# A change to a kernel

A Trainium2 kernel in raw Bass. Each change is traced through the code before it is run; then its result is given, and at the end why.

## The inputs

From the reference program:

~~~python
D_MODEL = 1024
BATCH = 1
SEQ = 512
DEPTH = 1
M_HEADS = 4
M_HEAD_DIM = 128
M_WIDTH = M_HEADS * M_HEAD_DIM
CONV_W = 4
CHUNK = 128
A_HEADS = 8
A_HEAD_DIM = 64
A_WIDTH = A_HEADS * A_HEAD_DIM
DIL_PATTERNS = ((128, 1), (512, 4), (2048, 16))
N_BUCKETS = 32
MAX_DISTANCE = 2048
MIX_WIDTH = M_WIDTH + A_WIDTH
IN_SIZES = (M_WIDTH, M_WIDTH, M_WIDTH, M_HEADS, M_HEADS, A_WIDTH, A_WIDTH, A_WIDTH)
IN_COLS = 3 * M_WIDTH + 2 * M_HEADS + 3 * A_WIDTH
PEER_HEADS = 8
N_KEYS = 128
N_EXPERTS = N_KEYS * N_KEYS
PEER_QDIM = 256
PEER_TOPK = 16
PEER_BLOCK = 128
EPS = 1e-6
DEPTH_2 = 2
CTX_LEN = 256
GRID_W = 64
N_MIXERS = 3
HEAD_DIM = 64
N_HEADS = D_MODEL // HEAD_DIM
N_KV_HEADS = max(1, N_HEADS // 4)
NA_WIN_H = 8
NA_WIN_W = 16
NA_QCOLS = 16
NA_KCOLS = NA_QCOLS + NA_WIN_W
SWA_RADIUS = 128
Q_BLOCK = 128
ROPE_THETA = 10000.0
D_FF = ((8 * D_MODEL // 3 + 127) // 128) * 128
CONV_W_2 = 3
RMS_EPS = 1e-6
NEG_INF = -1e30
N_LAYERS_NA = (DEPTH_2 + N_MIXERS - 1) // N_MIXERS
def setup_inputs(seed=0):
    out = dict(first_inputs(seed))
    for name, value in second_inputs(seed + 1).items():
        if name != "x":
            out[name + "_2"] = value
    return out
def setup_inputs(seed=0):
    import zlib
    import numpy as np
    out = dict(_drawn_inputs(seed))
    spreads = {}
    factors = {'norm1_g': 3.17,
     'conv_b': 4.444,
     'ig_b': 64.0,
     'mh_norm_g': 7.935,
     'skip_m': 8.0,
     'qn_g': 8.0,
     'kn_g': 8.0,
     'norm2_g': 8.0,
     'w_query': 4.022,
     'sub_keys1': 4.097,
     'sub_keys2': 4.085,
     'expert_u': 4.453,
     'expert_v': 4.028,
     'g_attn_2': 8.0,
     'g_ffn_2': 7.183,
     'na_g_q_2': 8.0,
     'na_g_k_2': 8.0,
     'na_rpb_2': 6.71,
     'swa_g_q_2': 8.0,
     'swa_g_k_2': 21.662,
     'swa_sink_2': 8.0,
     'ffn_conv_b_2': 7.74}
    for name, (base, spread) in spreads.items():
        noise = np.random.default_rng([zlib.crc32(name.encode()), seed]).standard_normal(out[name].shape)
        drawn = base * np.exp(spread * noise) if base else spread * noise
        out[name] = jnp.asarray(drawn.astype(out[name].dtype))
    for name, factor in factors.items():
        out[name] = (out[name] * factor).astype(out[name].dtype)
    return out
~~~

## The kernel

This version passes the check below. Parts that the changes do not touch are left out, as marked.

~~~python
import numpy as np
import concourse.bass as bass
from concourse import mybir
F32 = mybir.dt.float32
U32 = mybir.dt.uint32
FR = mybir.dt.float32r
ALU = mybir.AluOpType
ACT = mybir.ActivationFunctionType
AX_X = mybir.AxisListType.X
P = 128
BANK = 512
D = 1024
KD = D // P
SEQ = 512
CTX = 256
TOK = SEQ + CTX
TILES = SEQ // P
ALL_TILES = TOK // P
EPS = 1e-6
NEG = -1e30
RING = 4
M_HEADS = 4
CHUNKS = SEQ // P
UNITS = CHUNKS * M_HEADS
DIL_HEADS = 8
HEAD = 64
N_BUCKETS = 32
PEER_HEADS = 8
TOPK = 16
N_KEYS = 128
PICKS = PEER_HEADS * TOPK
NA_HEADS = 16
KV_HEADS = 4
GRID_W = 64
ROWS = SEQ // GRID_W
RPB_H = 15
# ... lines 37 to 39 left out
RADIUS = 128
# ... lines 41 to 45 left out
    na_gq=1, na_gk=1, swa_gq=1, swa_gk=1, sink=NA_HEADS,
# ... lines 47 to 50 left out
    out, at = {}, 0
# ... lines 52 to 59 left out
PICKS_AT = 8560
H_HIGH = 10240
BIG = H_HIGH + KD * TOK
H_LOW = 47064
FREE = BIG + 3 * KD * TOK
class Chain:
    def __init__(self, sem):
        self.sem, self.n = sem, 0
# ... lines 68 to 71 left out
    def restart(self, eng):
        eng.sem_clear(self.sem)
        self.n = 0
class Signal:
    def __init__(self, sem):
        self.sem, self.base = sem, 0
    def at(self, n):
        return n + self.base
class Core:
    def __init__(self, nc):
        self.nc = nc
        self.names = 0
        self.signals = {}
        self.psum = nc.alloc_psum_tensor("psum", [P, 8, BANK], F32)
        self.dve = Chain(nc.alloc_semaphore("vector_done"))
        self.act = Chain(nc.alloc_semaphore("scalar_done"))
        self.weights_in = [Signal(nc.alloc_semaphore(f"weights_in{r}")) for r in range(RING)]
        self.product_done = Signal(nc.alloc_semaphore("product_done"))
        self.bank_read = Signal(nc.alloc_semaphore("bank_read"))
        self.xT = self.place("xT", 0, KD, TOK)
        self.params = self.place("params", 6144, N_PARAMS)
        self.consts = self.place("consts", 6144 + 704, N_CONSTS)
        self.modT = self.place("modT", 8304, LAYERS * MODS, 2)
        self.gain = self.place("gain", 8512, 2, KD)
        self.h_high = self.place("h_high", H_HIGH, KD, TOK, dtype=FR)
        self.h_low = self.place("h_low", H_LOW, KD, TOK, dtype=FR)
        self.w_high, self.w_low, self.x_high, self.x_low = (self.shared(s) for s in ("w_high", "w_low", "x_high", "x_low"))
    def place(self, name, at, *shape, dtype=F32, rows=P):
        n = int(np.prod(shape))
        assert at + n <= SBUF_FLOATS, (name, at + n, SBUF_FLOATS)
        return self.nc.alloc_sbuf_tensor_at(name, [rows, *shape], dtype, offset=SBUF_START + 4 * at)
    def sem(self, name):
        return self.nc.alloc_semaphore(name)
    def shared(self, name):
        if name not in self.signals:
            self.signals[name] = Signal(self.nc.alloc_semaphore(name))
        return self.signals[name]
    def par(self, name, i=0, n=1):
        return self.params[:, bass.ds(i + PARAMS[name][0], n)]
    def const(self, name, rows=P):
        at, n = CONSTS[name]
        return self.consts[0:rows, at:at + n]
PIECES = ((0, SEQ), (SEQ, CTX))
def stage_load(k, t):
    loaded = k.sem("loaded")
# ... lines 117 to 125 left out
    nc.tensor.matmul(bank, w_high, x_high, start=first, stop=False)
    nc.tensor.matmul(bank, w_high, x_low, start=False, stop=False)
    return nc.tensor.matmul(bank, w_low, x_high, start=False, stop=last)
def product(k, block, w, n_chunks, k_chunks, pieces, high, low, at, epilogue, scalar=None, full=None, norm=None, parts=1,
            split_at=None, side=None):
# ... lines 131 to 138 left out
    per = RING // parts
    passes = n_chunks // per
# ... lines 141 to 250 left out
MOD_RING = 4
class Modulation:
    def __init__(self, k, t, jobs, cond_at, at, small_at=None):
        small_at = at + MOD_RING * D if small_at is None else small_at
        self.k, self.nc, self.jobs, self.w, self.c = k, k.nc, jobs, t["w_mod"], t["cond"]
        k.names += 1
        self.cond = k.place(f"mod_cond{k.names}", cond_at, 2, D)
        self.ring = [k.place(f"mod_w{k.names}_{r}", at + r * D, D) for r in range(MOD_RING)]
        self.products = k.place(f"mod_products{k.names}", small_at, D, dtype=mybir.dt.bfloat16)
        self.sums = k.place(f"mod_sums{k.names}", small_at + D // 2, len(jobs), 2)
        self.w_in = [k.shared(f"mod_w_in{r}") for r in range(MOD_RING)]
        self.cond_in, self.cond_ready, self.used = (k.shared("mod_" + x) for x in ("cond_in", "cond_ready", "used"))
    def block(self, i, it, r):
        first, step, _ = self.jobs[i]
# ... lines 265 to 282 left out
        for i, (_, _, conds) in enumerate(self.jobs):
# ... lines 284 to 309 left out
    def __init__(self, k, pieces, gain, shift=None, first=None):
        self.k, self.nc, self.pieces, self.gain, self.shift, self.first = k, k.nc, pieces, gain, shift, first
        k.names += 1
        self.width = sum(n for _, n in pieces)
        self.sq = k.place(f"norm_sq{k.names}", BIG, KD, TOK)
        self.h = k.place(f"norm_h{k.names}", BIG, KD, TOK)
        self.v, self.y, self.u = (k.place(f"norm_{x}{k.names}", BIG + (KD + i) * TOK, TOK) for i, x in enumerate("vyu"))
        self.sq_ready, self.pair_ready, self.sum_ready, self.v_ready, self.y_ready, self.h_ready = (
            k.shared(f"norm_{x}") for x in ("sq_ready", "pair_ready", "sum_ready", "v_ready", "y_ready", "h_ready"))
# ... lines 319 to 326 left out
        nc.scalar.activation(y, y, ACT.Exp, scale=-0.5).then_inc(self.y_ready.sem, 1)
# ... lines 328 to 352 left out
        for i, (t0, n) in enumerate(pieces):
# ... lines 354 to 436 left out
    def __init__(self, k):
        self.pT = k.place("projT", BIG, 16, SEQ)
        self.vm = k.place("vm", 24576, CHUNKS, BANK)
        self.va = k.place("va", 26624, CHUNKS, BANK)
        self.gates = k.place("gates", 28672, CHUNKS, 2 * M_HEADS)
        self.cT = k.place("convT", 28800, M_HEADS, SEQ)
        self.w_qk = k.place("w_qk", 30848, 2, M_HEADS, P)
        self.qT = k.place("m_qT", 31872, M_HEADS, SEQ)
        self.kT = k.place("m_kT", 33920, M_HEADS, SEQ)
        self.k_rows = k.place("m_k_rows", 35968, CHUNKS, M_HEADS, P)
        self.mixT = k.place("mixT", H_HIGH, KD, SEQ)
M_SCALE = P ** -0.5
# ... lines 449 to 451 left out
        k.sem(s) for s in ("w_qk_in", "conv_done", "c_ready", "qk_summed", "qk_taken", "k_rows_summed"))
# ... lines 453 to 496 left out
def stage_mlstm(k, t, f):
    nc = k.nc
    V = k.dve
# ... lines 500 to 508 left out
    lf, li, b, g, inter, mt, iw, den, wts, bl = (col(i) for i in range(10))
    bcast = k.place("m_bcast", small + 10 * UNITS, 4, UNITS)
    line = k.place("m_line", small + 14 * UNITS, 6, UNITS, rows=1)
# ... lines 512 to 526 left out
    with nc.Block() as block:
# ... lines 528 to 650 left out
        def _(pe):
# ... lines 652 to 656 left out
            nc.tensor.matmul(ps[0:UNITS, 2, 0:P], li[:, :], k.const("ident"), start=True, stop=True).then_inc(cum_summed, 1)
            pe.wait_ge(ml_ready, 1)
            nc.tensor.matmul(ps[0:1, 3, UNITS:2 * UNITS], mlT[:, :], k.const("ident", UNITS)[:, 0:UNITS], start=True, stop=True).then_inc(ml_turned, 1)
# ... lines 660 to 675 left out
            mm.then_inc(scored, 1)
# ... lines 677 to 679 left out
                mm = nc.tensor.transpose(flat4(0)[:, u, :], dm[:, u, :], k.const("ident"))
            mm.then_inc(turned, 1)
            pe.wait_ge(sdT_ready, 1)
            for n in range(CHUNKS):
                if n:
                    pe.wait_ge(num_taken, n)
                for h in range(M_HEADS):
                    o = slice((h % 2) * W1, (h % 2 + 1) * W1)
                    mm = nc.tensor.matmul(ps[:, 4 + h // 2, o], sdT[:, n * M_HEADS + h, :], v_aug[:, n * M_HEADS + h, :], start=True, stop=True)
                    if n:
                        mm = nc.tensor.matmul(ps[:, 6 + h // 2, o], f.qT[:, h, n * P:(n + 1) * P], state[:, n - 1, h, :], start=True, stop=True)
                mm.then_inc(num_summed, 1)
            pe.wait_ge(h_ready, 1)
            for h in range(M_HEADS):
                for n in range(CHUNKS):
# ... lines 695 to 701 stand in the diff
    n_sq = 2
    sq = k.place(f"{name}_sq", at, n_sq, TOK)
    spread = k.place(f"{name}_spread", at + n_sq * TOK, H // 2, P, dtype=FR, rows=H)
    v, y, u = (k.place(f"{name}_{x}", at + n_sq * TOK + H // 2 * P + i * TOK, TOK, rows=H) for i, x in enumerate(("v", "y", "u")))
    spread_in = k.place(f"{name}_spread_in", at + n_sq * TOK + H // 2 * P, H // 2, P, rows=H)
    y_high, y_low = (k.place(f"{name}_y_{x}", small_at + i * TOK, TOK, dtype=FR, rows=H) for i, x in enumerate(("high", "low")))
    counts = dict(spread_loaded=16, spread_ready=1, squared=n_jobs, summed=n_jobs, v_ready=1, y_ready=1, y_split=1, y_rounded=1, y_spread=n_jobs, scaled=n_jobs)
    sig = {x: k.shared("head_norm_" + x) for x in counts}
    wait = lambda eng, x, n: eng.wait_ge(sig[x].sem, sig[x].at(n))
# ... lines 711 to 713 left out
    bank = lambda j, i, n: k.psum[:, 2 + 2 * (j % 3) + i, 0:n]
    with k.nc.Block() as block:
# ... lines 716 to 740 left out
        def _(pe):
            if table:
                table.tensor(pe)
            for j, (_, pieces, _) in enumerate(jobs):
                wait(pe, "squared", j + 1)
                for i, (t0, n) in enumerate(pieces):
                    with_piece = [m for m, job in enumerate(jobs) if len(job[1]) > i]
                    mm = nc.tensor.matmul(k.psum[0:H, i, 0:n], sum_of(j), sq[:, j % n_sq, t0:t0 + n], start=(j == with_piece[0]), stop=(j == with_piece[-1]))
                mm.then_inc(sig["summed"].sem, 1)
            wait(pe, "spread_ready", 1)
            wait(pe, "y_split", 2)
            for j, (_, pieces, _) in enumerate(jobs):
                if j >= 3:
                    wait(pe, "scaled", j - 2)
                for i, (t0, n) in enumerate(pieces):
                    nc.tensor.matmul(bank(j, i, n), spread[:, j, :], y_high[:, t0:t0 + n], start=True, stop=False)
                    mm = nc.tensor.matmul(bank(j, i, n), spread[:, j, :], y_low[:, t0:t0 + n], start=False, stop=True)
# ... lines 758 to 763 stand in the diff
            wait(dve, "spread_ready", 1)
            for i, (t0, n) in enumerate(widest):
                ins = nc.vector.tensor_scalar(v[:, t0:t0 + n], k.psum[0:H, i, 0:n], 1.0 / HEAD, EPS, ALU.mult, ALU.add)
            ins.then_inc(sig["v_ready"].sem, 1)
            wait(dve, "y_ready", 1)
            newton(k, dve, y[:, 0:width], v[:, 0:width], u[:, 0:width])
            dve.sem_inc(sig["y_rounded"].sem, 1)
            wait(dve, "y_split", 1)
            nc.vector.tensor_tensor(y_low[:, 0:width], y[:, 0:width], y_high[:, 0:width].bitcast(F32), ALU.subtract).then_inc(sig["y_split"].sem, 1)
            for j, (x, pieces, gain) in enumerate(jobs):
# ... lines 774 to 777 left out
                ins.then_inc(sig["scaled"].sem, 1)
# ... lines 779 to 783 left out
class DilatedTable:
    LENGTH = SEQ + P
    def __init__(self, k, t, tab, at):
        self.k, self.nc, self.t, self.tab = k, k.nc, t, tab
        z = self.LENGTH
        self.rel = k.place("rel_bias", at, DIL_HEADS, rows=N_BUCKETS + 1)
        self.spread = k.place("rel_spread", at + 16, DIL_HEADS, P, rows=N_BUCKETS + 1)
        self.hot = k.place("bucket_hot", at + 16 + DIL_HEADS * P, z, rows=N_BUCKETS + 1)
        self.line = k.place("bias_line", at + 16 + DIL_HEADS * P + z, DIL_HEADS, z)
        self.tables_in, self.spread_ready, self.line_summed, self.line_ready, self.skew_out, self.skew_in = (k.sem("dil_" + s) for s in (
            "tables_in", "spread_ready", "line_summed", "line_ready", "skew_out", "skew_in"))
        self.skew = self.nc.dram_tensor("skew", (DIL_HEADS, P, z), F32)
        self.steps = [(h, z0, n, 6 + i) for h in range(DIL_HEADS) for i, (z0, n) in enumerate(((0, SEQ), (SEQ, P)))]
    def load(self, sp):
# ... lines 798 to 804 left out
        for h in range(DIL_HEADS):
            back = bass.AP(self.skew, h * P * z + P - 1, [[z - 1, P], [1, SEQ]])
            sp.dma_start(self.tab[:, h, :], back).then_inc(self.skew_in, 16)
        sp.wait_ge(self.skew_in, 16 * DIL_HEADS)
    def gpsimd(self, pool):
        pass
    def tensor(self, pe):
        pe.wait_ge(self.spread_ready, 1)
        for j, (h, z0, n, bank) in enumerate(self.steps):
            if j >= 2:
                pe.wait_ge(self.line_ready, j - 1)
            self.nc.tensor.matmul(self.k.psum[:, bank, 0:n], self.spread[:, h, :], self.hot[:, z0:z0 + n], start=True, stop=True
                                  ).then_inc(self.line_summed, 1)
        pe.wait_ge(self.line_ready, len(self.steps))
    def vector_first(self, dve):
        k, nc = self.k, self.nc
        dve.wait_ge(self.tables_in, 32)
        k.dve(dve, nc.vector.memset(self.spread[N_BUCKETS:N_BUCKETS + 1, :, :], 1.0))
        nc.vector.tensor_copy(self.spread[0:N_BUCKETS, :, :], self.rel[0:N_BUCKETS, :].unsqueeze(2).to_broadcast([N_BUCKETS, DIL_HEADS, P])
# ... lines 824 to 992 stand in the diff
            x = k.xT[:, bass.ds(it * per + r, 1), t0:t0 + n].rearrange("p o y -> p (o y)")
            k.nc.vector.scalar_tensor_tensor(x, bank, gate(it * per + r, i), x, ALU.mult, ALU.add).then_inc(k.bank_read.sem, 1)
    return epilogue
def copy_to(k, place, pieces):
    def epilogue(dve, it, r, banks):
        for i, bank in enumerate(banks):
            k.nc.vector.tensor_copy(place(it, r, i), bank).then_inc(k.bank_read.sem, 1)
    return epilogue
def one(buf, c, t0, n):
    return buf[:, bass.ds(c, 1), t0:t0 + n].rearrange("p o y -> p (o y)")
LATENT = ((0, SEQ),)
# ... lines 1004 to 1012 left out
        for (place, at), (_, end) in zip(targets, targets[1:]):
# ... lines 1014 to 1026 left out
    def __init__(self, k):
        self.qT = k.place("peer_qT", BIG, 2 * PEER_HEADS, SEQ)
        self.picks = k.place("picks", PICKS_AT, 3, SEQ)
        self.gelu = k.nc.dram_tensor("gelu_dram", (N_KEYS, N_KEYS, SEQ), F32).ap()
        self.gates = k.nc.dram_tensor("gates_dram", (SEQ // GATE_TOK, N_KEYS, N_KEYS, GATE_TOK), F32).ap()
GATE_TOK = 64
EIGHT = range(8)
FIND_CHUNKS, GATE_CHUNKS, LAST_CHUNKS = 14, 16, 8
# ... lines 1035 to 1037 left out
    V = k.dve
    H2 = 2 * PEER_HEADS
    at = BIG
# ... lines 1041 to 1046 left out
    keys = take("keys", H2, N_KEYS)
    qs = take("qs", H2, P)
    rest = take("rest", N_KEYS)
# ... lines 1050 to 1060 left out
    at = max(at, BIG + 2 * N_KEYS * GATE_TOK)
# ... lines 1062 to 1076 left out
     hot_ready, summed, taken) = (
# ... lines 1078 to 1085 left out
    half = GATE_CHUNKS // 2
# ... lines 1087 to 1170 left out
                    mm = nc.tensor.transpose(k.psum[:, 4, i * P:(i + 1) * P], out[i][:, :], k.const("ident"))
# ... lines 1172 to 1296 left out
    pair, quads = 2, 4
    at = BIG
# ... lines 1299 to 1400 left out
    def __init__(self, k, i):
        self.qk = k.place(f"qk{i}", BIG, 2 * KD, TOK)
        self.q = self.qk[:, 0:KD, :]
        self.key = self.qk[:, KD:2 * KD, :]
        self.v = k.place(f"v_rows{i}", BIG + 2 * KD * TOK, ALL_TILES, D)
def mod_col(k, layer, which, c, piece):
    return k.modT[:, bass.ds(c + (layer * MODS + which * KD), 1), piece]
def modulated_norm(k, layer, name, first, pieces):
    def gains(dve):
        j = layer * MODS + (first + 1) * KD
        for i in range(len(pieces)):
            k.dve(dve, k.nc.vector.scalar_tensor_tensor(k.gain[:, i, :], k.modT[:, j:j + KD, i], 1.0, k.par(name, layer * KD, KD), ALU.add, ALU.mult))
# ... lines 1413 to 1434 stand in the diff
        pass
# ... lines 1436 to 1447 stand in the diff
    with k.nc.Block() as block:
        product(k, block, t["na_qk"], 2 * KD, KD, both, k.h_high, k.h_low, FREE,
                copy_to(k, lambda it, r, i: one(b.qk, it * RING + r, *both[i]), both), norm=modulated_norm(k, layer, "g_attn", 0, both),
# ... lines 1451 to 1482 stand in the diff
                side=Modulation(k, t, ((MODS + 4 * KD, 2, 1), (MODS + 4 * KD + 1, 2, 1)), BIG + 2 * KD * TOK, BIG + 2 * KD * TOK + 2 * D, 43008))
def split_of_q(k, name, layer):
    return k.place(f"{name}_o_high", H_HIGH, KD, TOK, dtype=FR), k.place(f"{name}_o_low", BIG, KD, TOK, dtype=FR)
def stage_rope(k, t, jobs, at):
    nc = k.nc
    rope = k.place("rope", at, 2, SEQ)
    part = k.place("rope_part", at + 2 * SEQ, 2, SEQ)
    rope_in, swapped, turned = (k.sem("rope_" + s) for s in ("in", "swapped", "turned"))
    with nc.Block() as block:
# ... lines 1492 to 1495 left out
        def _(pe):
            for j, x in enumerate(jobs):
                if j >= 8:
                    pe.wait_ge(turned, j - 7)
                nc.tensor.matmul(k.psum[:, j % 8, :], k.const("swap"), x, start=True, stop=True).then_inc(swapped, 1)
        @block.vector
        def _(dve):
            dve.wait_ge(rope_in, 16)
            for j, x in enumerate(jobs):
# ... lines 1505 to 1507 left out
                nc.vector.tensor_tensor(x, x, part[:, j % 2, :], ALU.add).then_inc(turned, 1)
def swa_layer(k, t, layer):
    b = Layer(k, layer)
    both = PIECES
    with k.nc.Block() as block:
        product(k, block, t["swa_q"], KD, KD, LATENT, k.h_high, k.h_low, FREE, copy_to(k, lambda it, r, i: one(b.q, it * RING + r, 0, SEQ), LATENT),
                norm=modulated_norm(k, layer, "g_attn", 0, both))
    with k.nc.Block() as block:
        product(k, block, t["swa_k"], KV_HEADS, KD, both, k.h_high, k.h_low, FREE, copy_to(k, lambda it, r, i: one(b.key, it * RING + r, *both[i]), both))
# ... lines 1517 to 1556 stand in the diff
def conv_ffn(k, t, layer, pieces):
    nc = k.nc
    act_T = k.place(f"ffn_act{layer}", BIG, FF_CHUNKS, TOK)
    at = BIG + FF_CHUNKS * TOK
# ... lines 1561 to 1564 left out
    def epilogue(dve, it, r, banks):
        pair, gate = r // 2, r % 2
# ... lines 1567 to 1569 left out
        for (t0, n), bank in zip(pieces, banks):
            k.dve(dve, nc.vector.tensor_scalar(o[:, t0:t0 + n], bank, tap(1), k.par("ffn_b", j), ALU.mult, ALU.add))
        for (t0, n), bank in zip(pieces, banks):
            k.dve(dve, nc.vector.scalar_tensor_tensor(o[:, t0 + 1:t0 + n], bank[:, 0:n - 1], tap(0), o[:, t0 + 1:t0 + n], ALU.mult, ALU.add))
        for (t0, n), bank in zip(pieces, banks):
# ... lines 1575 to 1593 left out
def stage_store(k, out):
    stored = k.sem("stored")
    with k.nc.Block() as block:
        @block.sync
        def _(sp):
            sp.dma_start(out, k.xT[:, :, 0:SEQ]).then_inc(stored, 16)
            sp.wait_ge(stored, 16)
# ... lines 1601 to 1606 left out
    conv_ffn(k, t, 0, PIECES)
    swa_layer(k, t, 1)
    conv_ffn(k, t, 1, LATENT)
    stage_store(k, out)
# ... lines 1611 to 1617 stand in the diff
    parts = dict(
# ... lines 1619 to 1625 stand in the diff
    dist = SEQ - 1 - np.arange(SEQ + P)
    exact = N_BUCKETS // 2
    ratio = np.log(np.maximum(dist, 1).astype(f) / f(exact)) / np.log(2048 / exact)
    large = np.minimum(exact + (ratio * (N_BUCKETS - exact)).astype(np.int32), N_BUCKETS - 1)
# ... lines 1630 to 1646 left out
        kk, n = w.shape
        return cc(w.reshape(kk // P, P, n // P, P).transpose(2, 1, 0, 3)).reshape(n // P, P, -1)
    def blocks(w, width):
        kk, n = w.shape
# ... lines 1651 to 1660 left out
    at = 3 * mw + 2 * M_HEADS
    qa, ka, va = (w_in[:, at + i * aw:at + (i + 1) * aw] for i in range(3))
# ... lines 1663 to 1665 left out
    na = a["na_w_qkv_2"][0]
# ... lines 1667 to 1674 left out
        na_gq=np.tile(a["na_g_q_2"][0], 2)[:, None], na_gk=np.tile(a["na_g_k_2"][0], 2)[:, None],
        swa_gq=np.tile(a["swa_g_q_2"][0], 2)[:, None], swa_gk=np.tile(a["swa_g_k_2"][0], 2)[:, None],
        sink=rows(a["swa_sink_2"][0]),
# ... lines 1678 to 1687 left out
        keys=cc(np.stack([a["sub_keys1"][0], a["sub_keys2"][0]]).transpose(3, 1, 0, 2)).reshape(P, -1),
# ... lines 1689 to 1707 left out
~~~

## The check

Each version is built for the chip and then run in the instruction-level simulator with its race detector on. The run must end, and the outputs must be finite and agree with the reference within bounds. A version can fail by a data race, a semaphore race, a deadlock, NaN or inf, wrong values, a read of memory that it has not written, or a refusal by the build. The simulator fills memory that was never written with NaN and refuses most reads of bytes that still belong to an earlier tile.

## Change 1, to the kernel above

~~~diff
--- before.py
+++ after.py
@@ -695,7 +695,7 @@
                     mm = nc.tensor.transpose(ps[:, h, n * P:(n + 1) * P], num[:, n * M_HEADS + h, 0:P], k.const("ident"))
                 mm.then_inc(h_turned, 1)
 HEADS_AT_ONCE = 32
-def stage_head_norm(k, t, name, jobs, at, small_at, table=None):
+def stage_head_norm(k, t, name, jobs, at, small_at, table=None, queries=None):
     nc = k.nc
     H = HEADS_AT_ONCE
     n_jobs = len(jobs)
@@ -758,6 +758,7 @@
                 mm.then_inc(sig["y_spread"].sem, 1)
         @block.vector
         def _(dve):
+            negate_scale(k, dve, queries)
             if table:
                 table.vector_first(dve)
             wait(dve, "summed", n_jobs)
@@ -824,169 +825,175 @@
                               ).then_inc(self.spread_ready, 1)
         for j, (h, z0, n, bank) in enumerate(self.steps):
             dve.wait_ge(self.line_summed, j + 1)
-            nc.vector.tensor_copy(self.line[:, h, z0:z0 + n], k.psum[:, bank, 0:n]).then_inc(self.line_ready, 1)
+            nc.vector.tensor_scalar(self.line[:, h, z0:z0 + n], k.psum[:, bank, 0:n], -1.0, None, ALU.mult).then_inc(self.line_ready, 1)
     def vector_last(self, dve):
         pass
-def stage_attention(k, name, groups, units, stages, out, at, stat_at, sink=None):
+class Pair:
+    def __init__(self, q, keys, bias, values, out, opens=0, stores=(), sinks=None, heads_masked=0):
+        self.q, self.keys, self.bias, self.values, self.out = q, keys, bias, values, out
+        self.opens, self.stores, self.sinks, self.heads_masked = opens, stores, sinks, heads_masked
+        self.counts = [n for _, n in keys[0]]
+        self.n_keys = sum(self.counts)
+        self.n_columns = self.n_keys + (sinks is not None)
+        self.tiles = self.n_keys // P
+def stage_attention(k, name, pairs, at, stat_at, sink=None, table=None):
     nc = k.nc
     V = k.dve
-    units = [units(s) for s in range(2)]
-    n_group = len(units[0])
-    n_units = 2 * n_group
-    units = units[0] + units[1]
-    n_sc = 3 if n_units % 3 == 0 else 4
+    n_sc = 4
     sc = k.place(f"{name}_scores", at, n_sc, TOK)
     pT = k.place(f"{name}_probsT", at + n_sc * TOK, 2, TOK)
-    stat = k.place(f"{name}_stat", stat_at, 2 * n_sc)
-    staged, scored, reduced, exped, normed, turned, copied, summed, stored = (k.shared(f"attention_{s}") for s in (
-        "staged", "scored", "reduced", "exped", "normed", "turned", "copied", "summed", "stored"))
-    passes = groups // 2
-    n_stages = len(stages(0, 0))
-    n_out = len(out(0))
-    scale = HEAD ** -0.5
-    unit = lambda u: units[u % n_units]
-    keys = lambda u: sum(n for _, n in unit(u)[1])
-    nm = lambda b: stat[:, b:b + 1]
-    den = lambda b: stat[:, n_sc + b:n_sc + b + 1]
-    columns = lambda u: keys(u) + (sink is not None)
-    def all_passes(eng, run):
-        if passes > 1:
-            with eng.Fori(0, passes - 1) as it:
-                run(it, False)
-        run(passes - 1, True)
+    stat = k.place(f"{name}_stat", stat_at, 2 * n_sc + NA_HEADS)
+    scored, reduced, exped, inverted, normed, turned, copied, summed, stored = (k.shared(f"attention_{s}") for s in (
+        "scored", "reduced", "exped", "inverted", "normed", "turned", "copied", "summed", "stored"))
+    n = len(pairs)
+    buf = lambda w, half: 2 * (w % 2) + half
+    least = lambda w, half: stat[:, buf(w, half):buf(w, half) + 1]
+    den = lambda w, half: stat[:, n_sc + buf(w, half):n_sc + buf(w, half) + 1]
+    negated_sink = lambda head: stat[:, 2 * n_sc + head:2 * n_sc + head + 1]
+    bank = lambda half, part, m: k.psum[:, 2 * half + part, 0:m]
+    probs = lambda w, half, m: sc[:, buf(w, half), 0:m]
+    def turned_tile(half, j):
+        if j < 4:
+            return k.psum[:, 4 + half, j * P:(j + 1) * P]
+        return k.psum[:, 2 * half + 1, (j - 2) * P:(j - 1) * P]
     with nc.Block() as block:
         @block.gpsimd
         def _(pool):
-            with pool.Fori(0, passes) as it:
-                for s in range(2):
-                    pool.wait_ge(summed.sem, summed.at(it * n_units + (s + 1) * n_group))
-                    for to, source in stages(it * 2 + s, s):
-                        nc.gpsimd.tensor_copy(to, source).then_inc(staged.sem, 1)
+            for w, pair in enumerate(pairs):
+                for half in range(2):
+                    pool.wait_ge(inverted.sem, inverted.at(w + 1))
+                    p = probs(w, half, pair.n_keys)
+                    nc.gpsimd.tensor_scalar(p, p, den(w, half), None, ALU.mult).then_inc(normed.sem, 1)
+                if table:
+                    table.beside(pool, w)
         @block.tensor
         def _(pe):
-            pe.sem_inc(turned.sem, n_sc)
-            pe.sem_inc(summed.sem, n_units)
-            def score(it, u):
-                if u % n_group == 0:
-                    pe.wait_ge(staged.sem, staged.at(it * (2 * n_stages) + (u // n_group + 1) * n_stages))
-                pe.wait_ge(reduced.sem, reduced.at(it * n_units + (u + 1)))
-                for i, (kk, n) in enumerate(unit(u)[1]):
-                    mm = nc.tensor.matmul(k.psum[:, (u % 2) * 2 + i, 0:n], unit(u)[0], kk, start=True, stop=True)
-                mm.then_inc(scored.sem, 1)
-            def multiply(it, u):
-                _, _, _, values, o = unit(u)
-                pe.wait_ge(copied.sem, copied.at(it * n_units + (u + 2)))
-                if u % n_group == 0:
-                    pe.wait_ge(stored.sem, stored.at(it * (2 * n_out) + (u // n_group + 1) * n_out))
-                tiles = keys(u) // P
-                for j in range(tiles):
-                    mm = nc.tensor.matmul(o, values(j), pT[:, u % 2, j * P:(j + 1) * P], start=(j == 0), stop=(j == tiles - 1))
-                mm.then_inc(summed.sem, 1)
-            def run(it, last):
-                for u in range(n_units):
-                    pe.wait_ge(normed.sem, normed.at(it * n_units + (u + 1)))
-                    pe.wait_ge(copied.sem, copied.at(it * n_units + (u + 1)))
-                    for j in range(keys(u) // P):
-                        mm = nc.tensor.transpose(k.psum[:, 4 + j // 4, (j % 4) * P:(j % 4 + 1) * P], sc[:, u % n_sc, j * P:(j + 1) * P], k.const("ident"))
-                    mm.then_inc(turned.sem, 1)
-                    if u + 3 < n_units or not last:
-                        score(it, u + 3)
-                    if u:
-                        multiply(it, u - 1)
-                multiply(it, n_units - 1)
-            for u in range(3):
-                score(0, u)
-            all_passes(pe, run)
+            def score(w):
+                if w:
+                    pe.wait_ge(reduced.sem, reduced.at(2 * w))
+                for part, m in enumerate(pairs[w].counts):
+                    for half in range(2):
+                        mm = nc.tensor.matmul(bank(half, part, m), pairs[w].q[half], pairs[w].keys[half][part][0], start=True, stop=True)
+                        if part == len(pairs[w].counts) - 1:
+                            mm.then_inc(scored.sem, 1)
+            def turn(w, half):
+                pe.wait_ge(normed.sem, normed.at(2 * w + half + 1))
+                if w:
+                    pe.wait_ge(copied.sem, copied.at(2 * (w - 1) + half + 1))
+                for j in range(pairs[w].tiles):
+                    mm = nc.tensor.transpose(turned_tile(half, j), sc[:, buf(w, half), j * P:(j + 1) * P], k.const("ident"))
+                mm.then_inc(turned.sem, 1)
+            def multiply(w):
+                pair = pairs[w]
+                pe.wait_ge(copied.sem, copied.at(2 * w + 2))
+                if pair.opens:
+                    pe.wait_ge(stored.sem, stored.at(pair.opens))
+                for j in range(pair.tiles):
+                    for half in range(2):
+                        mm = nc.tensor.matmul(pair.out[half], pair.values[half](j), pT[:, half, j * P:(j + 1) * P], start=(j == 0), stop=(j == pair.tiles - 1))
+                        if j == pair.tiles - 1:
+                            mm.then_inc(summed.sem, 1)
+            score(0)
+            score(1)
+            for w in range(n):
+                turn(w, 0)
+                turn(w, 1)
+                if w + 2 < n:
+                    score(w + 2)
+                multiply(w)
         @block.vector
         def _(dve):
-            dve.sem_inc(reduced.sem, 2)
-            def gather(it, u):
-                b = u % n_units % n_sc
-                dve.wait_ge(scored.sem, scored.at(it * n_units + (u + 1)))
-                dve.wait_ge(turned.sem, turned.at(it * n_units + (u + 1)))
-                at_key = 0
-                if sink is not None:
-                    nc.vector.tensor_copy(sc[:, b, keys(u):columns(u)], sink(u % n_units))
-                for i, (_, n) in enumerate(unit(u)[1]):
-                    o, s = sc[:, b, at_key:at_key + n], k.psum[:, u % 2 * 2 + i, 0:n]
-                    if i == 0 and unit(u)[2] is not None:
-                        ins = nc.vector.scalar_tensor_tensor(o, s, scale, unit(u)[2](it * 2 + u // n_group), ALU.mult, ALU.add)
-                    else:
-                        ins = nc.vector.tensor_scalar(o, s, scale, None, ALU.mult)
-                    at_key += n
-                V(dve, ins)
-                nc.vector.tensor_reduce(nm(b), sc[:, b, 0:columns(u)], AX_X, ALU.max, negate=True).then_inc(reduced.sem, 1)
-            def norm(it, u):
-                b = u % n_sc
-                dve.wait_ge(exped.sem, exped.at(it * n_units + (u + 1)))
-                V(dve, nc.vector.reciprocal(den(b), den(b)))
-                p = sc[:, b, 0:keys(u)]
-                nc.vector.tensor_scalar(p, p, den(b), None, ALU.mult).then_inc(normed.sem, 1)
-            def run(it, last):
-                V.restart(dve)
-                for u in range(n_units):
-                    norm(it, u)
-                    if u + 2 < n_units or not last:
-                        gather(it, u + 2)
+            def invert(w):
+                dve.wait_ge(exped.sem, exped.at(2 * w + 2))
+                both = stat[:, n_sc + 2 * (w % 2):n_sc + 2 * (w % 2) + 2]
+                nc.vector.reciprocal(both, both).then_inc(inverted.sem, 1)
             V.restart(dve)
-            gather(0, 0)
-            gather(0, 1)
-            all_passes(dve, run)
+            if sink is not None:
+                V(dve, nc.vector.tensor_scalar(stat[:, 2 * n_sc:2 * n_sc + NA_HEADS], sink, -1.0, None, ALU.mult))
+            for w, pair in enumerate(pairs):
+                if w:
+                    invert(w - 1)
+                if pair.heads_masked:
+                    dve.wait_ge(table.masked, pair.heads_masked)
+                second = len(pair.counts) == 2
+                first = [3e38 if sink is None else negated_sink(pair.sinks[half]) for half in range(2)]
+                for half in range(2):
+                    dve.wait_ge(scored.sem, scored.at(2 * w + half + 1))
+                    if w >= 2:
+                        dve.wait_ge(turned.sem, turned.at(2 * (w - 2) + half + 1))
+                    if sink is not None:
+                        nc.vector.tensor_copy(sc[:, buf(w, half), pair.n_keys:pair.n_columns], negated_sink(pair.sinks[half]))
+                    if second or pair.bias is None:
+                        lo = pair.counts[0] if second else 0
+                        m = pair.counts[-1]
+                        ins = nc.vector.tensor_scalar(sc[:, buf(w, half), lo:lo + m], bank(half, int(second), m), 1.0, first[half], ALU.mult, ALU.min,
+                                                      accum_out=least(w, half))
+                        ins.then_inc(V.sem if second else reduced.sem, 1)
+                        if second:
+                            V.n += 1
+                if pair.bias is None:
+                    continue
+                for half in range(2):
+                    if second:
+                        dve.wait_ge(V.sem, V.n - 1 + half)
+                    m = pair.counts[0]
+                    nc.vector.tensor_tensor_reduce(sc[:, buf(w, half), 0:m], bank(half, 0, m), pair.bias[half], 1.0, least(w, half) if second else first[half],
+                                                   ALU.add, ALU.min, least(w, half)).then_inc(reduced.sem, 1)
+            invert(n - 1)
         @block.scalar
         def _(act):
-            act.sem_inc(copied.sem, 1)
-            act.sem_inc(stored.sem, n_out)
-            def exp(it, u):
-                b = u % n_units % n_sc
-                act.wait_ge(reduced.sem, reduced.at(it * n_units + (u + 3)))
-                p = sc[:, b, 0:columns(u)]
-                nc.scalar.activation(p, p, ACT.Exp, bias=nm(b), accum_out=den(b)).then_inc(exped.sem, 1)
-            def store(it, s):
-                act.wait_ge(summed.sem, summed.at(it * n_units + (n_units + (s + 1) * n_group)))
-                for to, source in out(it * 2 + s):
+            def exp(w):
+                for half in range(2):
+                    act.wait_ge(reduced.sem, reduced.at(2 * w + half + 1))
+                    p = probs(w, half, pairs[w].n_columns)
+                    nc.scalar.activation(p, p, ACT.Exp, bias=least(w, half), scale=-1.0, accum_out=den(w, half)).then_inc(exped.sem, 1)
+            def copy(w, half):
+                act.wait_ge(turned.sem, turned.at(2 * w + half + 1))
+                if w:
+                    act.wait_ge(summed.sem, summed.at(2 * w))
+                tiles = pairs[w].tiles
+                m = min(tiles, 4) * P
+                ins = nc.scalar.activation(pT[:, half, 0:m], k.psum[:, 4 + half, 0:m], ACT.Copy)
+                if tiles > 4:
+                    rest = (tiles - 4) * P
+                    ins = nc.scalar.activation(pT[:, half, m:m + rest], k.psum[:, 2 * half + 1, 2 * P:2 * P + rest], ACT.Copy)
+                ins.then_inc(copied.sem, 1)
+            def store(w):
+                if pairs[w].stores:
+                    act.wait_ge(summed.sem, summed.at(2 * w + 2))
+                for to, source in pairs[w].stores:
                     nc.scalar.activation(to, source, ACT.Copy).then_inc(stored.sem, 1)
-            def run(it, last):
-                for u in range(n_units):
-                    act.wait_ge(turned.sem, turned.at(it * n_units + (u + 1 + n_sc)))
-                    act.wait_ge(summed.sem, summed.at(it * n_units + (n_units + u - 1)))
-                    n = keys(u)
-                    nc.scalar.activation(pT[:, u % 2, 0:n], k.psum[:, 4:6, :].rearrange("p b n -> p (b n)")[:, 0:n], ACT.Copy).then_inc(copied.sem, 1)
-                    if u + 2 < n_units or not last:
-                        exp(it, u + 2)
-                    if u == n_group:
-                        store(it, 0)
-                store(it, 1)
-            exp(0, 0)
-            exp(0, 1)
-            all_passes(act, run)
-    for s in (scored, exped, normed):
-        s.base += passes * n_units
-    for s, grant in ((reduced, 2), (turned, n_sc), (summed, n_units), (copied, 1)):
-        s.base += passes * n_units + grant
-    staged.base += groups * n_stages
-    stored.base += (groups + 1) * n_out
+            exp(0)
+            exp(1)
+            for w in range(n):
+                copy(w, 0)
+                copy(w, 1)
+                if w:
+                    store(w - 1)
+                if w + 2 < n:
+                    exp(w + 2)
+            store(n - 1)
+    for s in (scored, reduced, exped, normed, turned, copied, summed):
+        s.base += 2 * n
+    inverted.base += n
+    stored.base += sum(len(pair.stores) for pair in pairs)
+HALVES = (slice(0, HEAD), slice(HEAD, P))
+def negate_scale(k, dve, column):
+    k.dve(dve, k.nc.vector.tensor_scalar(column, column, -HEAD ** -0.5, None, ALU.mult))
 def stage_dilated(k, t, f):
     tab = k.place("dil_tab", 28800, DIL_HEADS, SEQ)
-    q, key = f.pT[:, 8:12, :], f.pT[:, 12:16, :]
     stage_head_norm(k, t, "dil_norm", [(f.pT[:, c, :], LATENT, k.par("qn_g" if c < 12 else "kn_g", c % 4)) for c in range(8, 16)], 40000, 46000,
-                    DilatedTable(k, t, tab, 32896))
-    sets = [[k.place(f"dil_{s}{i}", 33000 + (i * 3 + j) * SEQ, SEQ) for j, s in enumerate(("qs", "ks", "vs"))] for i in range(2)]
-    by_tile = lambda vs: vs[:, :].rearrange("p (t d) -> p t d", d=P)
-    def units(s):
-        qs, ks, vs = sets[s]
-        made = []
-        for half in range(2):
-            h = slice(half * HEAD, (half + 1) * HEAD)
-            for i in range(TILES):
-                n = (i + 1) * P
-                made.append((qs[h, i * P:(i + 1) * P], [(ks[h, 0:n], n)],
-                             lambda g, half=half, i=i, n=n: one(tab, g * 2 + half, (3 - i) * P, n),
-                             lambda j, h=h, v=by_tile(vs): v[:, j, h], k.psum[h, 6, i * P:(i + 1) * P]))
-        return made
-    def stages(g, s):
-        qs, ks, vs = sets[s]
-        return [(qs[:, :], one(f.pT, g + 8, 0, SEQ)), (ks[:, :], one(f.pT, g + 12, 0, SEQ)), (by_tile(vs), f.va[:, :, bass.ds(g * P, P)])]
-    stage_attention(k, "dil", DIL_HEADS // 2, units, stages, lambda g: [(one(f.mixT, g + 4, 0, SEQ), k.psum[:, 6, :])], 37000, PICKS_AT)
+                    DilatedTable(k, t, tab, 32896), queries=k.par("qn_g", 0, 4))
+    pairs = []
+    for g in range(DIL_HEADS // 2):
+        for i in range(TILES):
+            m = (i + 1) * P
+            pairs.append(Pair([f.pT[h, 8 + g, i * P:m] for h in HALVES], [[(f.pT[h, 12 + g, 0:m], m)] for h in HALVES],
+                              [tab[:, 2 * g + half, (3 - i) * P:(3 - i) * P + m] for half in range(2)],
+                              [lambda j, lo=g * P + half * HEAD: f.va[:, j, lo:lo + HEAD] for half in range(2)],
+                              [k.psum[h, 6 + g % 2, i * P:m] for h in HALVES], max(0, g - 1) if i == 0 else 0,
+                              [(f.mixT[:, 4 + g, :], k.psum[:, 6 + g % 2, :])] if i == TILES - 1 else ()))
+    stage_attention(k, "dil", pairs, 37000, PICKS_AT)
 def add_to_x(k, gate, pieces, per=RING):
     def epilogue(dve, it, r, banks):
         for i, ((t0, n), bank) in enumerate(zip(pieces, banks)):
@@ -1413,22 +1420,22 @@
     return Norm(k, pieces, lambda i, c: k.gain[:, i, c:c + 1], lambda i, c: mod_col(k, layer, first, c, i), gains)
 class NaTable:
     BY_LOAD = 4
+    FIRST = 4
+    PAIRS = ALL_TILES
     def __init__(self, k, t, tab):
         self.k, self.nc, self.rows, self.tab = k, k.nc, t["rpb_rows"], tab
         self.loaded = [k.sem(f"na_table_in{i}") for i in range(NA_HEADS // self.BY_LOAD)]
-        self.cleared = k.sem("na_table_cleared")
-        self.by_vector = (3,)
+        self.cleared, self.masked = k.sem("na_table_cleared"), k.sem("na_heads_masked")
     def load(self, sp):
         sp.wait_ge(self.cleared, 2)
         for h in range(NA_HEADS):
             for half in range(2):
                 row = bass.AP(self.rows.tensor, h * RPB_H * GRID_W * P + GRID_W - 1, [[P - 1, GRID_W], [GRID_W * P, RPB_H], [1, GRID_W]])
                 sp.dma_start(self.tab[half * HEAD:(half + 1) * HEAD, h, half:half + RPB_H, :], row).then_inc(self.loaded[h // self.BY_LOAD], 16)
-    def mask(self, eng, which, i):
+    def mask(self, pool, h):
         window = self.k.const("window").unsqueeze(1).to_broadcast([P, RPB_H + 1, GRID_W])
-        eng.wait_ge(self.loaded[i], 2 * 16 * self.BY_LOAD)
-        for h in range(i * self.BY_LOAD, (i + 1) * self.BY_LOAD):
-            which.tensor_tensor(self.tab[:, h, :, :], self.tab[:, h, :, :], window, ALU.add)
+        pool.wait_ge(self.loaded[h // self.BY_LOAD], 2 * 16 * self.BY_LOAD)
+        self.nc.gpsimd.tensor_tensor(self.tab[:, h, :, :], window, self.tab[:, h, :, :], ALU.subtract).then_inc(self.masked, 1)
     def tensor(self, pe):
         pass
     def vector_first(self, dve):
@@ -1436,12 +1443,14 @@
     def gpsimd(self, pool):
         for s in (0, RPB_H):
             self.nc.gpsimd.memset(self.tab[:, :, s, :], 0.0).then_inc(self.cleared, 1)
-        for i in range(len(self.loaded)):
-            if i not in self.by_vector:
-                self.mask(pool, self.nc.gpsimd, i)
+        for h in range(self.FIRST):
+            self.mask(pool, h)
+    def beside(self, pool, w):
+        g, i = w // self.PAIRS, w % self.PAIRS
+        if i in (1, 3) and self.FIRST + 2 * g + i // 2 < NA_HEADS:
+            self.mask(pool, self.FIRST + 2 * g + i // 2)
     def vector_last(self, dve):
-        for i in self.by_vector:
-            self.mask(dve, self.nc.vector, i)
+        pass
 def na_layer(k, t, layer):
     b = Layer(k, layer)
     both = PIECES
@@ -1451,32 +1460,26 @@
                 side=Modulation(k, t, ((MODS, 1, 2), (MODS + 2 * KD, 1, 1)), 28672, 28672 + 2 * D, 43008))
     stage_rows(k, t["na_v"], 2, BANK, ALL_TILES, lambda n, i: [(b.v[:, i, n * BANK:(n + 1) * BANK], 0, BANK)], FREE)
     tab = k.place("na_tab", FREE, NA_HEADS, RPB_H + 1, GRID_W)
+    table = NaTable(k, t, tab)
     stage_head_norm(k, t, "na_norm", [(x[:, c, :], both, k.par(g)) for x, g in ((b.q, "na_gq"), (b.key, "na_gk")) for c in range(KD)],
-                    H_HIGH, FREE + NA_HEADS * (RPB_H + 1) * GRID_W, NaTable(k, t, tab))
-    behind = FREE + NA_HEADS * (RPB_H + 1) * GRID_W
-    sets = [[k.place(f"na_{s}{i}", set_at[j], TOK) for j, s in enumerate(("qs", "ks", "vs"))]
-            for i, set_at in enumerate(((H_HIGH, H_HIGH + TOK, H_HIGH + 2 * TOK), (behind, behind + TOK, PICKS_AT)))]
-    by_tile = lambda vs: vs[:, :].rearrange("p (t d) -> p t d", d=P)
-    def units(s):
-        qs, ks, vs = sets[s]
-        v = by_tile(vs)
-        made = []
-        for half in range(2):
-            h = slice(half * HEAD, (half + 1) * HEAD)
-            context = (ks[h, SEQ:TOK], CTX)
-            for i in range(TILES):
-                made.append((qs[h, i * P:(i + 1) * P], [(ks[h, 0:SEQ], SEQ), context],
-                             lambda g, half=half, i=i: tab[:, bass.ds(g * 2 + half, 1), 7 - 2 * i:15 - 2 * i, :].rearrange("p o s c -> p (o s c)"),
-                             lambda j, h=h: v[:, j, h], k.psum[h, 6, i * P:(i + 1) * P]))
-            for i in range(CTX // P):
-                made.append((qs[h, SEQ + i * P:SEQ + (i + 1) * P], [context], None,
-                             lambda j, h=h: v[:, TILES + j, h], k.psum[h, 7, i * P:(i + 1) * P]))
-        return made
-    def stages(g, s):
-        qs, ks, vs = sets[s]
-        return [(qs[:, :], one(b.q, g, 0, TOK)), (ks[:, :], one(b.key, g, 0, TOK)), (by_tile(vs), b.v[:, :, bass.ds(g * P, P)])]
-    stage_attention(k, "na", NA_HEADS // 2, units, stages,
-                    lambda g: [(one(b.q, g, t0, n), k.psum[:, 6 + i, 0:n]) for i, (t0, n) in enumerate(both)], H_HIGH + 3 * TOK, PICKS_AT + TOK)
+                    H_HIGH, FREE + NA_HEADS * (RPB_H + 1) * GRID_W, table, queries=k.par("na_gq"))
+    pairs = []
+    for g in range(NA_HEADS // 2):
+        context = [(b.key[h, g, SEQ:TOK], CTX) for h in HALVES]
+        for i in range(ALL_TILES):
+            latent, c = i < TILES, i - TILES
+            rows = slice(i * P, (i + 1) * P)
+            at_tile = [k.psum[h, 6, rows] if latent else k.psum[h, 7, c * P:(c + 1) * P] for h in HALVES]
+            stores = ()
+            if i == TILES - 1:
+                stores = [(b.q[:, g, 0:SEQ], k.psum[:, 6, :])]
+            elif i == ALL_TILES - 1:
+                stores = [(b.q[:, g, SEQ:TOK], k.psum[:, 7, 0:CTX])]
+            pairs.append(Pair([b.q[h, g, rows] for h in HALVES], [([(b.key[h, g, 0:SEQ], SEQ)] if latent else []) + [x] for h, x in zip(HALVES, context)],
+                              [tab[:, 2 * g + half, 7 - 2 * i:15 - 2 * i, :].rearrange("p s c -> p (s c)") for half in range(2)] if latent else None,
+                              [lambda j, lo=g * P + half * HEAD, first=0 if latent else TILES: b.v[:, first + j, lo:lo + HEAD] for half in range(2)],
+                              at_tile, 2 * (g - 1) + (1 if latent else 2) if g and i in (0, TILES) else 0, stores, heads_masked=2 * (g + 1) if i == 0 else 0))
+    stage_attention(k, "na", pairs, H_HIGH, PICKS_AT, table=table)
     with k.nc.Block() as block:
         high, low = split_of_q(k, "na", layer)
         product(k, block, t["na_o"], KD, KD, both, high, low, FREE, add_to_x(k, lambda c, i: mod_col(k, layer, 2, c, i), both), full=b.q,
@@ -1517,40 +1520,23 @@
     width = KV_HEADS * HEAD
     stage_rows(k, t["swa_v"], 1, width, ALL_TILES, lambda n, i: [(b.v[:, i, 0:width], 0, width)], FREE)
     stage_head_norm(k, t, "swa_norm", [(b.q[:, c, :], LATENT, k.par("swa_gq")) for c in range(KD)]
-                    + [(b.key[:, c, :], both, k.par("swa_gk")) for c in range(KV_HEADS)], FREE, H_HIGH)
+                    + [(b.key[:, c, :], both, k.par("swa_gk")) for c in range(KV_HEADS)], FREE, H_HIGH, queries=k.par("swa_gq"))
     stage_rope(k, t, [b.q[:, c, 0:SEQ] for c in range(KD)] + [b.key[:, c, 0:SEQ] for c in range(KV_HEADS)], FREE)
     per = 2
-    set_size = per * SEQ + TOK + ALL_TILES * HEAD + 2 * per + 4
-    sets = []
-    for i in range(2):
-        o = FREE + i * set_size
-        sets.append((k.place(f"swa_qs{i}", o, per, SEQ), k.place(f"swa_ks{i}", o + per * SEQ, TOK),
-                     k.place(f"swa_vs{i}", o + per * SEQ + TOK, ALL_TILES, HEAD),
-                     k.place(f"swa_sinks{i}", o + per * SEQ + TOK + ALL_TILES * HEAD, 2 * per)))
-    def units(s):
-        qs, ks, vs, _ = sets[s]
-        made = []
+    pairs = []
+    for g in range(KV_HEADS):
         for qc in range(per):
-            for half in range(2):
-                h = slice(half * HEAD, (half + 1) * HEAD)
-                for i in range(TILES):
-                    lo, hi = max(0, i - 1), min(TILES, i + 2)
-                    n = (hi - lo) * P
-                    y = (lo - (i - 1)) * P
-                    made.append((qs[h, qc, i * P:(i + 1) * P], [(ks[h, lo * P:hi * P], n), (ks[h, SEQ:TOK], CTX)],
-                                 lambda g, y=y, n=n: k.const("band")[:, y:y + n],
-                                 lambda j, lo=lo, hi=hi: vs[:, lo + j if j < hi - lo else TILES + j - (hi - lo), :],
-                                 k.psum[h, 6 + qc, i * P:(i + 1) * P]))
-        return made
-    def sink(u):
-        s, head = u // (2 * per * TILES), u // TILES % (2 * per)
-        return sets[s][3][:, head:head + 1]
-    def stages(g, s):
-        qs, ks, vs, sinks = sets[s]
-        return [(qs[:, :, :], b.q[:, bass.ds(g * per, per), 0:SEQ]), (ks[:, :], one(b.key, g, 0, TOK)),
-                (vs[:, :, :], b.v[:, :, bass.ds(g * HEAD, HEAD)]), (sinks[:, :], k.par("sink", g * (2 * per), 2 * per))]
-    stage_attention(k, "swa", KV_HEADS, units, stages,
-                    lambda g: [(one(b.q, g * per + c, 0, SEQ), k.psum[:, 6 + c, :]) for c in range(per)], FREE + 2 * set_size, PICKS_AT, sink)
+            for i in range(TILES):
+                lo, hi = max(0, i - 1), min(TILES, i + 2)
+                m = (hi - lo) * P
+                y = (lo - (i - 1)) * P
+                q = g * per + qc
+                value = lambda j, lo=lo, hi=hi, g=g: b.v[:, lo + j if j < hi - lo else TILES + j - (hi - lo), g * HEAD:(g + 1) * HEAD]
+                pairs.append(Pair([b.q[h, q, i * P:(i + 1) * P] for h in HALVES], [[(b.key[h, g, lo * P:hi * P], m), (b.key[h, g, SEQ:TOK], CTX)] for h in HALVES],
+                                  [k.const("band")[:, y:y + m]] * 2, [value] * 2, [k.psum[h, 6 + qc, i * P:(i + 1) * P] for h in HALVES],
+                                  2 * (g - 1) + qc + 1 if g and i == 0 else 0, [(b.q[:, q, 0:SEQ], k.psum[:, 6 + qc, :])] if i == TILES - 1 else (),
+                                  sinks=(2 * q, 2 * q + 1)))
+    stage_attention(k, "swa", pairs, FREE, PICKS_AT, sink=k.par("sink", 0, NA_HEADS))
     with k.nc.Block() as block:
         high, low = split_of_q(k, "swa", layer)
         product(k, block, t["swa_o"], KD, KD, LATENT, high, low, FREE, add_to_x(k, lambda c, i: mod_col(k, layer, 2, c, i), LATENT), full=b.q)
@@ -1611,7 +1597,7 @@
 def outside_window():
     qc, kc = np.arange(P)[:, None] % GRID_W, np.arange(GRID_W)[None]
     start = np.clip(qc - 8, 0, GRID_W - 16)
-    return np.where((kc >= start) & (kc < start + 16), 0, NEG)
+    return np.where((kc >= start) & (kc < start + 16), 0, -NEG)
 def constants():
     f = np.float32
     p, x = np.arange(P)[:, None], np.arange(P)[None, :]
@@ -1619,7 +1605,7 @@
         ident=p == x, tri=p <= x, ones=np.ones((P, P)), iota=np.broadcast_to(x, (P, P)),
         heads=np.arange(HEAD)[None] == HEADS_AT_ONCE - 2 + p // HEAD, window=outside_window(), swap=p == (x // HEAD) * HEAD + (x % HEAD + HEAD // 2) % HEAD,
         causal=np.where(x <= p, 0, NEG), iota16=np.broadcast_to(np.arange(TOPK)[None], (P, TOPK)),
-        band=np.where(np.abs(p + P - np.arange(3 * P)[None]) <= RADIUS, 0, NEG))
+        band=np.where(np.abs(p + P - np.arange(3 * P)[None]) <= RADIUS, 0, -NEG))
     consts = np.concatenate([np.asarray(parts[n], f) for n in CONST_SIZES], 1)
     pick = np.zeros((UNITS, UNITS, P), f)
     pick[np.arange(UNITS), np.arange(UNITS)] = 1
~~~

### Trace

1. Hunks in order.
- `stage_head_norm` gains `queries`; `negate_scale` scales gain columns of `params` by -1/8 on the Vector queue.
- `DilatedTable.vector_first` writes `line` negated.
- `stage_attention` is rewritten over `Pair` objects: scores in PSUM banks 0-3, transposes in banks 4-5 plus part of banks 1 and 3, outputs in 6-7, four `sc` buffers, two `pT` halves, a new semaphore `inverted`, and no `staged`.
- `stage_dilated`, `na_layer` and `swa_layer` build pairs straight from q, key and v.
- `NaTable` masks head by head on gpsimd, partly during the attention, counted by `masked`.
- `window` and `band` change sign.

2. Signs. With q scaled by -1/8, a score is the negated logit. The dilated line is negated, `window - tab` gives 1e30 or -rpb, and `band` adds 1e30. `ACT.Exp` with `scale=-1.0, bias=least` gives exp(least - x), which is exp(logit - max). The sink column holds the negated sink. Every bias follows the same convention, so the algebra is consistent.
The use of `first` as second scalar of `tensor_scalar` with `accum_out` needs it to start the minimum, not clamp each element. The Trainium skill does not say which, so this stays a small risk for the sink layer.

3. Gain scaling. `negate_scale` goes through `k.dve`, the completion chain, before the later `scaled` work in the same Vector program. Widths are 4 columns for `qn_g` (jobs use `c % 4`) and 1 for the others. The exact gain read is left out, but its `scaled` increment is issued by Vector.

4. Space. NA: `sc` takes 4*768 = 3072 floats and `pT` 1536, so H_HIGH+4608 lies inside the 6144 floats before BIG. Dilated: 37000+4608 = 41608, after `tab`, which ends at 32896. SWA starts at FREE, where its norm buffers are finished. `stat` is 24 floats at PICKS_AT. No live operand is overlapped.

5. Head masks. `FIRST` = 4 masks heads 0-3 in the norm block. At w=1 and w=3 gpsimd masks heads 4 and 5; group 2 (w=12) waits for `masked` >= 6. At w=6g+1 and 6g+3 the pattern continues, and group 7 needs 16, reached in group 5. Each mask waits 2*16*4 = 128 on its load semaphore, which is eight DMAs of 16. No head is used early, and no cycle appears.

6. Could the main pipeline deadlock? PE issues score 0, score 1, turn 0, score 2, multiply 0, turn 1. Score 1 needs `reduced` 2, from Vector trip 0. Turn 0 needs `normed`, from `inverted` 1, which Vector issues at the head of trip 1 after `exped` 2. ACT issued exp 0 before that. Vector trip 2 needs `scored` 5 and `turned` 1, both issued by then. ACT's copy 0 precedes exp 2; multiply 0 waits `copied` 2. A middle trip repeats this, and the last trip has no score and ends with `invert(n - 1)`. It runs out cleanly.

7. Output banks. NA w=6 waits `stored` 1, issued by store(3); w=10 waits 2, from store(5). Dilated alternates banks 6 and 7, and w=8 waits 1, from store(3). SWA w=8 waits 1. The two halves of `multiply` write partitions 0-63 and 64-127, different quadrants, so their interleaved `start=(j == 0)` do not clear each other's written bits.

8. SBUF reuse. Vector rewrites `sc` of w-2 after `turned` of that half. That implies gpsimd has normed it and read `den`, and ACT's exp is done. `pT` is rewritten after `summed` 2w. Base updates are 2n for the paired counts and n for `inverted`, matching the increments. `V.sem` counts two per two-part pair, waited at `V.n - 1 + half`. These orders hold.

9. The shared score banks. `bank(half, 1, m)` is bank 2*half+1, columns 0:256. `turned_tile` for j >= 4 returns `k.psum[:, 2 * half + 1, (j - 2) * P:(j - 1) * P]`, the same bank, columns 256:512. NA latent pairs have 4+2 = 6 tiles, and SWA pairs 4 or 5. Is PE's write to bank 1 ordered with Vector's read of bank 1?
Take NA, w=0. Vector's trip 1 issues `invert(0)`, then `tensor_scalar` on bank 1, waiting `scored` 3 and, as w < 2, no `turned`. Turn(0,0) waits `normed` 1, which depends on `invert(0)` only, and score 1 already filled bank 1. So PE's transposes of tiles 4 and 5 into bank 1 and Vector's read of pair 1's context scores both follow `invert(0)`, and neither waits for the other. In a middle trip Vector waits `turned` of w-2, one pair too old to help. The bytes are disjoint, yet bank and quadrants are the same.

10. A second meeting in the same banks. Copy(0,1) on ACT reads `k.psum[:, 2 * half + 1, 2 * P:2 * P + rest]`, bank 3, after `turned` 2. PE issues score(2) right after turn(0,1), waiting only `reduced` 4, and writes bank 3 columns 0:256. The `copied` 2 wait sits in `multiply(0)`, after score(2). So a PE write and an ACT read of bank 3 are unordered too. The PSUM page of the Trainium skill says that two engines on one bank and quadrant at once raise a collision, even at disjoint columns, and calls for guarding by bank. In `score`, no wait closes this.

11. Other bank pairs. Scores of the two halves use different row tiles but banks 0 and 2, and later 1 and 3, so no row-tile clash. Banks 4 and 5 are rewritten only after `copied` of the previous pair and the same half. Score rewrites banks 0-3 after `reduced` of all earlier pairs. Only the upper halves of banks 1 and 3 stay unguarded. Dilated has at most four tiles and never reaches them.

12. Weighing. Values, waits and space agree as printed. The accumulator's start value is a lesser doubt. What stands out is PSUM banks 1 and 3 in the NA attention, written by PE while Vector or ACT reads them with no semaphore between. The bytes do not overlap, so a byte-level check could let it through, but a bank conflict counts as a data race here. The forecast is a data race, first in the NA attention, with real room for a pass.

Verdict before the run: it fails with a data race (chance of passing: 42 in 100).

### Result

The version failed with a data race.

~~~text
PsumBankConflict: PSUM bank conflict (core 0): PE WRITE(psum) and the earlier DVE READ(psum) both use PSUM bank 1, partitions 0-31, and nothing orders them: the earlier instruction is DVE instruction #3139 and engine PE is only synchronized with DVE instructions through #3138.
Prior Instruction I-11336 : DVE TensorScalarPtr wait:S[attention_scored]>=35 out=[dt.float32@na_scores_9742_set+2048:[[3072, 128], [1, 256]], dt.float32@na_stat_9744_set+2:[[24, 128], [1, 1]]] in=[dt.float32@psum_set+512:[[4096, 128], [1, 256]], 1, 300000000000000000000000000000000000000] op0=AluOpType.mult reverse0=False op1=AluOpType.min reverse1=False apply_transpose=False is_tensor_scalar_addr=False is_scalar_tensor_tensor=False is_tensor_tensor_scan=False negate_second_output=False  update:S[vector_done]++1
Current Instruction I-9980 :  PE Matmult out=[dt.float32@psum_set+768:[[4096, 128], [1, 128]]] in=[dt.float32@consts_51_set:[[1296, 128], [1, 128]], dt.float32@na_scores_9742_set+512:[[3072, 128], [1, 128]]] start_tensor_calc=True stop_tensor_calc=True is_transpose=True tile_size=(128, 128) tile_position=(0, 0) 
~~~

## Trying a fix

Step 9 found this fault. `attention_scored>=35` is base 32 plus 3, so the DVE read is NA pair 1's context scores in bank 1; `psum_set+768` is pair 0's tile 4. Step 10's unguarded `score` write against ACT's read is mended too.

~~~diff
--- before.py
+++ after.py
@@ -873,4 +873,6 @@
                     pe.wait_ge(reduced.sem, reduced.at(2 * w))
                 for part, m in enumerate(pairs[w].counts):
+                    if part and w >= 2 and pairs[w - 2].tiles > 4:
+                        pe.wait_ge(copied.sem, copied.at(2 * (w - 1)))
                     for half in range(2):
                         mm = nc.tensor.matmul(bank(half, part, m), pairs[w].q[half], pairs[w].keys[half][part][0], start=True, stop=True)
@@ -881,4 +883,6 @@
                 if w:
                     pe.wait_ge(copied.sem, copied.at(2 * (w - 1) + half + 1))
+                if pairs[w].tiles > 4:
+                    pe.wait_ge(reduced.sem, reduced.at(min(2 * w + half + 3, 2 * n)))
                 for j in range(pairs[w].tiles):
                     mm = nc.tensor.transpose(turned_tile(half, j), sc[:, buf(w, half), j * P:(j + 1) * P], k.const("ident"))
~~~

Transposes into banks 1 and 3 now follow Vector's reads of pair w+1, which also orders ACT's copy after them. The next context scores there follow that copy. Vector's trip w+1 needs only `scored` of w+1 and `turned` of w-1, both issued earlier, so no cycle appears; the cap at 2n covers the last pair. Hidden SWA faults, such as the accumulator's start value, remain the main risk. Chance of passing: 82 in 100.

The patched version passed the check.

The pass confirms that ordering banks 1 and 3 clears the conflict and leaves no deadlock; it was not run on a chip, and neither wait was tested alone. The note on the patch says that Vector's trip w+1 needs only `scored` and `turned`, but `invert(w)` also waits `exped` 2w+2, and the first pair of an NA head group waits `table.masked`. Both rest on work that does not depend on `turn(w, half)`, so there is still no cycle. The patch cures the fault and keeps the layout. It gives up some overlap: tiles 0 to 3 in banks 4 and 5 now also wait for `reduced`, although only tiles 4 and 5 need it. The wait could stand before `j == 4`, or those tiles could go through bank `4 + half` in a second round.

## Why change 1 failed

The deciding rule, in the message and in the Trainium skill's PSUM page, is that two engines may not be in one bank and quadrant at once, disjoint columns included. Before the change the transposes went to bank `4 + j // 4`, which no score used, so no wait between them and the reads of scores was needed.

On a chip. A chip whose accesses overlap raises PSUM_COLLISION and may return wrong data; that overlap was not run.

The trace in hindsight. Step 9 decided it, naming the very pair of accesses.

Step 10's second fault, PE's `score(2)` against ACT's copy from bank 3, is real by the printed waits, but no run showed it by itself; the patched version orders the two with the wait on `copied` in `score`. A third meeting, ACT's copy from banks 1 and 3 against Vector's read of the next pair's scores, is not named in the trace; it was ordered before the patch too, since ACT's `exp(w + 1)`, which waits for that pair's `reduced`, comes before `copy(w, half)`.

The question in step 12, whether disjoint bytes would let it through, is settled: the checker compares banks and partitions. The patched version leaves the `accum_out` line of step 2 as it was and its outputs are within bounds, so that doubt named no failure. Step 3 leaned on a left-out gain read.

To carry over. When a change puts more data into the free columns of a PSUM bank, check that every access by two engines to that bank and quadrant is ordered by a semaphore, even where the columns are disjoint.
